# A change to a kernel

A Trainium2 kernel in raw Bass. Each change is traced through the code before it is run; then its result is given, and at the end why.

## The inputs

From the reference program:

~~~python
D_MODEL = 1024
BATCH = 1
SEQ = 2048
DEPTH = 1
N_META = 16
D_SSM = D_MODEL // 2
D_POOL = D_MODEL - D_SSM
SSM_GROUP = 16
SSM_GROUPS = D_SSM // SSM_GROUP
SSM_STATE = 64
POOL_WINDOWS = (2, 4, 8, 16)
POOL_GROUPS = len(POOL_WINDOWS)
POOL_GROUP_DIM = D_POOL // POOL_GROUPS
D_FF = ((8 * D_MODEL // 3 + 255) // 256) * 256
STEP_MIN = 1e-3
STEP_MAX = 1e-1
EPS = 1e-6
_first_inputs = first_inputs
_narrow_inputs = first_inputs
CHUNK = 64
D_MIX = D_MODEL
D_ATT = D_MIX // 2
N_ATT_HEADS = 8
ATT_HEAD_DIM = D_ATT // N_ATT_HEADS
LEFT_CHUNKS = 8
BAND = (LEFT_CHUNKS + 1) * CHUNK
REL_CLIP = 128
D_GLA_V = D_MIX - D_ATT
N_GLA_HEADS = 4
D_GLA_K = D_GLA_V // 2
GLA_HEAD_K = D_GLA_K // N_GLA_HEADS
GLA_HEAD_V = D_GLA_V // N_GLA_HEADS
GLA_LOW_RANK = 16
GLA_TAU = 16.0
D_PLE = 256
LN_EPS = 1e-5
RMS_EPS = 1e-6
DEEPNORM_ALPHA = (2.0 * DEPTH) ** 0.25
DEEPNORM_BETA = (8.0 * DEPTH) ** -0.25
D_IN_PROJ = 4 * D_ATT + 2 * D_GLA_K + 2 * D_GLA_V + GLA_LOW_RANK
def setup_inputs(seed=0):
    out = dict(first_inputs(seed))
    for name, value in second_inputs(seed + 1).items():
        if name != "x":
            out[name + "_2"] = value
    return out
def setup_inputs(seed=0):
    import zlib
    import numpy as np
    out = dict(_drawn_inputs(seed))
    spreads = {}
    factors = {}
    for name, (base, spread) in spreads.items():
        noise = np.random.default_rng([zlib.crc32(name.encode()), seed]).standard_normal(out[name].shape)
        drawn = base * np.exp(spread * noise) if base else spread * noise
        out[name] = __import__('jax').numpy.asarray(drawn.astype(out[name].dtype))
    for name, factor in factors.items():
        out[name] = (out[name] * factor).astype(out[name].dtype)
    return out
~~~

## The kernel

This version passes the check below. Parts that the changes do not touch are left out, as marked.

~~~python
import math
from contextlib import ExitStack
import numpy as np
import concourse.bass as bass
from concourse import mybir
F32 = mybir.dt.float32
F32R = mybir.dt.float32r
U32 = mybir.dt.uint32
ALU = mybir.AluOpType
ACT = mybir.ActivationFunctionType
P = 128
D = 1024
KT = D // P
TOK = 2048
META = 16
NT = TOK // P
CH = 8
NCH = (TOK + META) // CH
MCH = META // CH
G, H, PS = 32, 16, 64
NQ = G // 2
W5 = 512
DFF = 2816
NJ = DFF // P
HALF = TOK // 2
HT = HALF // P
NWIN = 4
EPS = 1e-6
# ... lines 29 to 32 left out
AD = 64
# ... lines 34 to 46 left out
    def up(self):
        self.n += 1
        return self.sem, self.by
class Core:
    def __init__(self, nc, ctx, t):
# ... lines 52 to 54 left out
        self.banks = [ctx.enter_context(nc.psum_tensor(f"bank{i}", [P, 2, W5], F32))
# ... lines 56 to 67 left out
    def events(self, engine, n):
        return [self.event(engine) for _ in range(n)]
    def loads(self, n, queue="sp"):
        return [self.event(queue, 16) for _ in range(n)]
# ... lines 72 to 84 left out
    def sb(self, stack, name, shape, dt=F32, side=None):
        n = self.names[name] = self.names.get(name, 0) + 1
        return stack.enter_context(self.nc.sbuf_tensor(
            name if n == 1 else f"{name}_{n}", shape, dt, side=side))
    def quarter(self, i):
        plain = self.sb(self.ctx, f"quarter{i}", [P, 4, D], F32, "right")
        self.rounded.append(self.nc.alloc_sbuf_tensor_at(
            f"quarter{i}_rounded", [P, 4, D], F32R, offset=self.nc.sbuf_top))
        return plain
# ... lines 94 to 96 left out
    def bank(self, i):
        return self.banks[i // 2][:, i % 2, :]
# ... lines 99 to 110 left out
def turns(e, out, tiles, ident):
    for j, tile in enumerate(tiles):
        ins = e.transpose(out[:, j * P:(j + 1) * P], tile, ident[:, :])
    return ins
def spread(ap, n):
    return bass.AP(tensor=ap.tensor, offset=ap.offset, ap=[list(x) for x in ap.ap] + [[0, n]])
def low_part(e, lo, src, hi):
    return e.tensor_tensor(lo, src, hi.bitcast(F32), ALU.subtract)
def row_source(c, name, n=D):
    rows = c.t["rows"]
    return bass.AP(tensor=rows.tensor, offset=rows.offset + ROWS[name], ap=[[0, P], [1, n]])
def by_time(dram):
    return dram.rearrange("(b p s) d -> b s p d", b=2, s=CH)
def build(nc, t):
    ctx = ExitStack()
    with ctx:
        c = Core(nc, ctx, t)
        c.rs2 = c.sb(ctx, "rs2", [P, NT])
        c.h1 = c.scratch("h1", [TOK, D])
        c.h2 = c.scratch("h2", [TOK, D])
# ... lines 131 to 137 stand in the diff
                    u_grp = c.sb(keep_u, "u_grp", [P, 2, G, CH, H])
# ... lines 139 to 155 stand in the diff
    p1, p2, p3, p4 = tmps
    tt(p1, xr, yr, ALU.mult)
    tt(p2, xi, yi, ALU.mult)
# ... lines 159 to 165 left out
def input_projection(c, u_grp, vT, tab):
    t, bank, ident = c.t, c.bank, c.ident
    NX = 2
    TW = 32
    tiles = [-1] + list(range(NT))
    n_all = len(tiles)
    with ExitStack() as st:
# ... lines 173 to 194 left out
        squared, w_high, x_high, root, u_out, stepped, mags, sines = c.events("act", 8)
        (meta_zero, w_low, x_low, mean_sq, rstd, v_out, vT_out, dve_step, decay, angle,
         small_made) = c.events("dve", 11)
        x_turned, product, v_turned = c.events("pe", 3)
        def root_of(n):
            return max(n, 1)
        def sync(e):
            def fetch(n):
                i, r = n % NX, tiles[n]
                if r < 0:
                    e.wait_ge(*meta_zero(1))
                    e.dma_start(xr[0:META, i, :], t["meta_tokens"]).then_inc(*x_in[i].up())
                    return
                if n >= NX:
                    e.wait_ge(*squared(n - NX + 1))
                    e.wait_ge(*x_turned(2 * (n - NX) + 2))
                e.dma_start(xr[:, i, :], xv[r // CH, r % CH]).then_inc(*x_in[i].up())
# ... lines 212 to 235 left out
        def gpsimd(e):
# ... lines 237 to 267 left out
            while n < NCH:
# ... lines 269 to 272 left out
                for lo in range(1, m, TW):
                    hi = min(lo + TW, m)
# ... lines 275 to 299 left out
        def scalar(e):
            def turn(n):
                i, x2 = n % NX, n % 2
                e.wait_ge(*x_in[i](n // NX + 1))
                if n == 0:
                    e.wait_ge(*meta_zero(1))
                e.activation(junk[:, :], xr[:, i, :], ACT.Square,
                             accum_out=ss[:, n:n + 1]).then_inc(*squared.up())
                for g in range(2):
                    e.wait_ge(*x_turned(2 * n + g + 1))
                    if n >= 2:
                        e.wait_ge(*product(2 * (n - 2) + 2))
                    e.activation(xT_hi[:, x2, 4 * g:4 * g + 4, :],
                                 bank(g).rearrange("p (j c) -> p j c", j=4),
                                 ACT.Copy).then_inc(*x_high.up())
            for k in range(KT):
# ... lines 316 to 318 left out
                e.activation(w_hi[:, k, :], w_st[:, k % 2, :], ACT.Copy,
                             scale=c.col("g1", k)).then_inc(*w_high.up())
# ... lines 321 to 347 left out
        def vector(e):
            def turn(n):
                x2 = n % 2
                for g in range(2):
                    e.wait_ge(*x_high(2 * n + g + 1))
                    low_part(e, xT_lo[:, x2, 4 * g:4 * g + 4, :],
                             bank(g).rearrange("p (j c) -> p j c", j=4),
                             xT_hi[:, x2, 4 * g:4 * g + 4, :]).then_inc(*x_low.up())
# ... lines 356 to 408 left out
            for n in range(1, n_all + 2):
# ... lines 410 to 425 left out
                if n >= 2:
# ... lines 427 to 430 left out
                    else:
                        lo = META + (r // CH) * HALF + r % CH
# ... lines 433 to 446 left out
        def tensor(e):
            def turn(n):
                i = n % NX
                e.wait_ge(*x_in[i](n // NX + 1))
                if n == 0:
                    e.wait_ge(*meta_zero(1))
                    e.wait_ge(*ident_made(2))
                for g in range(2):
                    if n >= 1:
                        e.wait_ge(*x_low(2 * (n - 1) + g + 1))
                    turns(e, bank(g), [xr[:, i, k * P:(k + 1) * P] for k in range(4 * g, 4 * g + 4)],
                          ident).then_inc(*x_turned.up())
            def multiply(n):
# ... lines 460 to 464 left out
                for part in range(2):
                    cs, out = slice(part * W5, (part + 1) * W5), bank(2 + 2 * x2 + part)
                    for k in range(KT):
                        if n == 0 and part == 0:
                            e.wait_ge(*w_low(k + 1))
                        done = products(e, out, (xT_hi[:, x2, k, :], xT_lo[:, x2, k, :]),
                                        (w_hi[:, k, cs], w_lo[:, k, cs]), k == 0, k == KT - 1)
                    done.then_inc(*product.up())
            turn(0)
            for n in range(1, n_all + 2):
# ... lines 475 to 478 left out
                if n >= 2:
# ... lines 480 to 483 left out
                    turns(e, bank(6 + m % 2), [v_tok[:, m % 2, j * P:(j + 1) * P]
                                               for j in range(NWIN)], ident).then_inc(*v_turned.up())
        with c.nc.allow_non_contiguous_dma(reason="the meta tokens' 8192 values"):
            c.stage(sync=sync, gpsimd=gpsimd, scalar=scalar, vector=vector, tensor=tensor)
def ssm_steps(c, stack, early):
    stage = c.sb(early, "stage", [P, 2, D], F32, "right")
    return dict(Tc=c.sb(stack, "Tc", [P, NQ, NCH]), Ts=c.sb(stack, "Ts", [P, NQ, NCH]),
                rho=c.sb(stack, "rho", [P, NQ]), um8=c.sb(stack, "um8", [P, MCH, G]),
                small=c.sb(early, "tab_small", [P, 24, NQ], F32, "right"),
                pw=c.sb(early, "powers", [P, 2, NQ, CH + 1], F32, "right"), stage=stage,
# ... lines 494 to 500 stand in the diff
            Er=c.sb(st, "Er", [P, NQ, P]), Ei=c.sb(st, "Ei", [P, NQ, P]),
# ... lines 502 to 510 stand in the diff
    with ExitStack() as st:
        W = [c.sb(st, f"W{x}", [P, NQ, CH, H]) for x in "ri"]
        tmp = c.sb(st, "tab_tmp", [P, 4, HQ, CH, H])
# ... lines 514 to 658 left out
def ssm_run(c, tab, u_grp, g_tok):
    bank, ident = c.bank, c.ident
# ... lines 661 to 666 left out
        S = c.sb(st, "S_ring", [P, 3, 2, NS])
# ... lines 668 to 782 left out
def gate_and_pool(c, g_tok, vT, yT):
    t, bank, ident = c.t, c.bank, c.ident
    L = META + TOK
    with ExitStack() as st:
# ... lines 787 to 800 left out
        def scalar(e):
            for n in range(17):
                k, m = divmod(n, 4)
                if n < 16:
# ... lines 805 to 811 left out
                    e.activation(dst, bank(4 + m).rearrange("d (p s) -> d p s", s=CH), ACT.Copy,
                                 scale=c.col("pscale", k)).then_inc(*yp_out.up())
# ... lines 814 to 857 left out
        def tensor(e):
            for n in range(17):
                k, m = divmod(n, 4)
                if n < 16:
                    if n >= 2:
                        e.wait_ge(*gT_out(n - 1))
                    turns(e, bank(n % 2), [g_tok[:, r // CH, r % CH, k * P:(k + 1) * P]
                                           for r in range(4 * m, 4 * m + 4)],
                          ident).then_inc(*g_turned.up())
# ... lines 867 to 873 left out
                if n >= 1:
# ... lines 875 to 877 left out
                        e.wait_ge(*glu_in(1))
                    if m >= 2:
                        e.wait_ge(*sigm(m - 1))
# ... lines 881 to 889 stand in the diff
        w_st = c.sb(st, "wout_stage", [P, 2, D])
        y_hi = c.sb(st, "y_hi", [P, 2, KT, P], F32R)
        y_lo = c.sb(st, "y_lo", [P, 2, KT, P], F32R)
        sq = c.sb(st, "y_sq", [P, KT, P])
        s4 = c.sb(st, "y_sq4", [P, 2, 2, P])
        s2 = c.sb(st, "y_sq2", [P, 2, P])
        rs = c.sb(st, "rs_mix", [P, NT, 2])
        ones = c.sb(st, "ones_col", [P, 1])
# ... lines 898 to 914 stand in the diff
                e.dma_start(w_st[:, k % 2, :], t["w_out"][0, k * P:(k + 1) * P, :]).then_inc(
                    *w_in[k % 2].up())
                if k == 0:
# ... lines 918 to 923 stand in the diff
            e.memset(ones[:, :], 1.0).then_inc(*ones_made.up())
        def scalar(e):
            def split_y(n):
                i, src = n % 2, yT[:, :, n * P:(n + 1) * P]
                if n >= 2:
                    e.wait_ge(*product(4 * (n - 2) + 4))
                e.activation(y_hi[:, i], src, ACT.Copy).then_inc(*y_high.up())
                if n >= 1:
                    e.wait_ge(*sq4(n))
                e.activation(sq[:, :, :], src, ACT.Square).then_inc(*y_sq.up())
# ... lines 934 to 939 stand in the diff
                             scale=c.col("mixg", k)).then_inc(*w_high.up())
                if k == 0:
                    split_y(0)
                if k == 2:
                    root(0)
            for n in range(NT):
                x = n % NX
# ... lines 947 to 959 stand in the diff
                e.wait_ge(*y_high(n + 1))
                low_part(e, y_lo[:, i], src, y_hi[:, i]).then_inc(*y_low.up())
                four = sq[:, :, :].rearrange("p (m k) c -> p m k c", m=2)
                e.wait_ge(*y_sq(n + 1))
                e.tensor_tensor(s4[:, :, :, :], four[:, :, 0:2, :], four[:, :, 2:4, :],
                                ALU.add).then_inc(*sq4.up())
                e.wait_ge(*sq4(n + 1))
                if n >= 1:
                    e.wait_ge(*y_sum(n))
                e.tensor_tensor(s2[:, :, :], s4[:, :, 0, :], s4[:, :, 1, :], ALU.add).then_inc(
                    *sq2.up())
            def root(n):
                e.wait_ge(*y_sum(n + 1))
                e.tensor_scalar(rs[:, n, :], bank(7)[:, 0:2], 1.0 / W5, EPS, ALU.mult,
                                ALU.add).then_inc(*y_ms.up())
                e.wait_ge(*y_root(n + 1))
                e.reciprocal(rs[:, n, :], rs[:, n, :]).then_inc(*y_rstd.up())
            def add(n, part):
                x = n % NX
                for half in range(2):
                    k, cs = 4 * n + 2 * part + half, slice(half * W5, (half + 1) * W5)
                    e.wait_ge(*product(k + 1))
                    if part == 0 and half == 0:
                        e.wait_ge(*y_rstd(n + 1))
                        e.wait_ge(*x_in[x](n // NX + 1))
                    if part == 1:
                        e.wait_ge(*h1(k - 1))
                    e.scalar_tensor_tensor(
                        xr[:, x, cs], bank(k % NB), rs[:, n, part:part + 1], xr[:, x, cs],
                        ALU.mult, ALU.add).then_inc(*h1.up())
            for k in range(KT):
                e.wait_ge(*w_high(k + 1))
                e.scalar_tensor_tensor(
                    w_lo[:, k, :], w_st[:, k % 2, :], c.col("mixg", k), w_hi[:, k, :].bitcast(F32),
                    ALU.mult, ALU.subtract).then_inc(*w_low.up())
                if k == 0:
# ... lines 996 to 1012 stand in the diff
                if n == 0:
                    e.wait_ge(*ones_made(1))
                else:
                    e.wait_ge(*y_ms(n))
# ... lines 1017 to 1019 left out
                done.then_inc(*y_sum.up())
            def multiply(n, part):
                i = n % 2
                for half in range(2):
                    cnt, cs = 4 * n + 2 * part + half, slice(half * W5, (half + 1) * W5)
                    if half == 0 and part == 0:
                        e.wait_ge(*y_low(n + 1))
                    if cnt >= NB:
                        e.wait_ge(*h1(cnt - NB + 1))
                    for k in range(4 * part, 4 * part + 4):
                        if n == 0 and half == 0:
                            e.wait_ge(*w_low(k + 1))
# ... lines 1032 to 1040 stand in the diff
        c.stage(sync=sync, gpsimd=gpsimd, scalar=scalar, vector=vector, tensor=tensor)
class Leaving:
    def __init__(self, c, stack, acc):
        self.c, self.acc = c, acc
        self.gf, self.lg, self.lb = (c.sb(stack, f"row_{n}", [P, D])
                                     for n in ("gf", "lin_g", "lin_b"))
        self.junk = c.sb(stack, "h_junk", [P, D])
# ... lines 1048 to 1053 left out
    def events(self):
        c = self.c
        self.h_sq, self.h_root, self.h_n = c.events("act", 3)
        (self.h_gf, self.h_st, self.h_mv, self.h_eps, self.h_var, self.h_rl, self.h_shift,
         self.h_b) = c.events("dve", 8)
        self.h_g, = c.events("pool", 1)
        self.h2_st = c.loads(HT)
    def scalar(self, e, group, ready=None):
        acc = self.acc
# ... lines 1063 to 1076 left out
    def vector(self, e, group, rows_in):
        acc = self.acc
# ... lines 1079 to 1098 left out
        e.reciprocal(self.rl[:, ts_], ss).then_inc(*self.h_rl.up())
# ... lines 1100 to 1102 left out
    def gpsimd(self, e, group):
        acc = self.acc
        for i in range(4 * group, 4 * group + 4):
            e.wait_ge(*self.h_n(i + 1))
            e.tensor_tensor(acc[:, i, :], acc[:, i, :], self.lg[:, :], ALU.mult).then_inc(
                *self.h_g.up())
    def shift_out(self, e, group):
        acc = self.acc
        for i in range(4 * group, 4 * group + 4):
            e.wait_ge(*self.h_g(i + 1))
            e.tensor_tensor(acc[:, i, :], acc[:, i, :], self.lb[:, :], ALU.add).then_inc(
                *self.h_b.up())
    def store(self, e, half, group):
        for i in range(4 * group, 4 * group + 4):
            e.wait_ge(*self.h_b(i + 1))
            e.dma_start(self.h2v[half, i], self.acc[:, i, :]).then_inc(*self.h2_st[i].up())
# ... lines 1119 to 1131 stand in the diff
        wd_hi = c.sb(st, "down_hi", [P, D], F32R)
        wd_lo = c.sb(st, "down_lo", [P, D], F32R)
        f_hi = c.sb(st, "ff_hi", [P, 2, HALF], F32R)
        f_lo = c.sb(st, "ff_lo", [P, 2, HALF], F32R)
        sil, ff = (x[:, 3, :].rearrange("p (a b) -> p a b", a=2) for x in quarters)
        gate = t["w_gate"][0].rearrange("(k p) f -> p k f", p=P)
        up = t["w_up"][0].rearrange("(k p) f -> p k f", p=P)
        h1v = by_time(c.h1[:, :])
        g2_in, rows_in, gu_in, down_in = c.loads(4)
        h1_in, acc_in = c.loads(3), c.loads(HT)
        n_high, gu_high, d_high, silu, f_high = c.events("act", 5)
        scaled, n_low, gu_low, d_low, mult, f_low, added = c.events("dve", 7)
# ... lines 1144 to 1182 stand in the diff
                e.dma_start(row[:, :], row_source(c, name)).then_inc(*rows_in.up())
            for J in range(LAST + 1):
                if J >= 1:
                    load_down(J)
                if J + 2 <= LAST:
# ... lines 1188 to 1209 stand in the diff
            for i in range(HT):
                e.wait_ge(*acc_in[i](2))
        def gpsimd(e):
            leave.gpsimd(e, 0)
            leave.gpsimd(e, 1)
# ... lines 1215 to 1226 stand in the diff
            def split_down(J):
                e.wait_ge(*down_in(J + 1))
                if J >= 1:
                    e.wait_ge(*down_mm(8 * (J - 1) + 8))
                e.activation(wd_hi[:, :], wst[:, 2, :], ACT.Copy).then_inc(*d_high.up())
            def gate_up(J, nh):
                e.wait_ge(*gu_mm(4 * J + 2 * nh + 1))
                if J >= 1:
                    e.wait_ge(*mult(2 * (J - 1) + nh + 1))
                e.activation(sil[:, nh, :], bank(2 * nh), ACT.Silu).then_inc(*silu.up())
                e.wait_ge(*mult(2 * J + nh + 1))
                if J >= 2:
# ... lines 1239 to 1248 stand in the diff
                if J + 1 <= LAST:
                    split_gate_up(J + 1)
                if J == NJ:
                    for i in range(HT):
                        turn(1, i)
                if J in (NJ, NJ + 1):
                    leave.scalar(e, J - NJ, lambda i: added(8 * (NJ - 1) + i + 1))
                if J <= LAST:
# ... lines 1257 to 1278 stand in the diff
                low_part(e, wd_lo[:, :], wst[:, 2, :], wd_hi[:, :]).then_inc(*d_low.up())
            def gate_up(J, nh):
                cs = slice(nh * W5, (nh + 1) * W5)
                e.wait_ge(*silu(2 * J + nh + 1))
                e.wait_ge(*gu_mm(4 * J + 2 * nh + 2))
                e.tensor_tensor(ff[:, nh, :], sil[:, nh, :], bank(2 * nh + 1), ALU.mult).then_inc(
                    *mult.up())
                e.wait_ge(*f_high(2 * J + nh + 1))
                low_part(e, f_lo[:, J % 2, cs], ff[:, nh, :], f_hi[:, J % 2, cs]).then_inc(
                    *f_low.up())
            def add(J, m):
                pair = pair_of(J, m)
                if J % NJ == 0:
                    e.wait_ge(*acc_in[m](J // NJ + 1))
# ... lines 1293 to 1315 stand in the diff
                    leave.vector(e, J - NJ, rows_in)
                if J <= LAST:
                    gate_up(J, 0)
                    if J == NJ + 1:
                        leave.shift_out(e, 1)
                    gate_up(J, 1)
                    if J == NJ:
                        leave.shift_out(e, 0)
                if J >= 1 and J != NJ:
                    for m in range(HT):
                        add(J - 1, m)
        def pair_of(J, m):
# ... lines 1328 to 1358 stand in the diff
                if m == 0:
                    e.wait_ge(*d_low(J + 1))
                if m % 4 == 0:
# ... lines 1362 to 1364 left out
                elif m == 2:
                    e.wait_ge(*mult(2 * (J + 1) + 1) if J < LAST else added(8 * (J - 1) + 6))
                elif J:
                    e.wait_ge(*added(8 * (J - 1) + 7 + m))
                for nh in range(2):
                    cs = slice(nh * W5, (nh + 1) * W5)
# ... lines 1371 to 1378 stand in the diff
                        turn(1, m)
                        down(J - 1, m)
                if J <= LAST:
                    gate_up(J, 0)
                    gate_up(J, 1)
                if J >= 1 and J != NJ:
                    for m in range(HT):
# ... lines 1386 to 1396 left out
def gla_order():
# ... lines 1398 to 1400 left out
    for half, t0, dt in ((0, 30.0, 1.6), (1, 86.5, 0.82)):
        def turn(j):
            return t0 + 2 * dt * j
# ... lines 1404 to 1430 left out
def project(c, leave, quarters, first):
    t, bank, banks, ident = c.t, c.bank, c.banks, c.ident
# ... lines 1433 to 1439 left out
    with ExitStack() as st:
# ... lines 1441 to 1443 left out
        wst = c.sb(st, "pw_stage", [P, 2, 2, W5])
# ... lines 1445 to 1476 left out
        h_turned, product, kd_turned, kv_mm, within_mm, o_mm = c.events("pe", 6)
        consts, gated = c.events("pool", 2)
        leave.events()
        heads = [c.across("sp") for _ in range(2)]
# ... lines 1481 to 1683 left out
        def scalar(e):
            for what, *at in order():
                if what == "weights":
                    n, piece = at
                    ks = slice(2 * piece, 2 * piece + 2)
# ... lines 1689 to 1708 left out
                elif what == "product":
# ... lines 1710 to 1713 left out
                    scale = -0.125 if name == "q" else 0.125 if name == "gqk" and m < 4 else 1.0
# ... lines 1715 to 1717 left out
                    e.activation(o_sb[0:rows, cnt % 2, :], bank(bank_of["product", n, m])[0:rows, :],
                                 ACT.Silu if name in ("ag", "gg") else ACT.Copy,
                                 scale=scale).then_inc(*out.up())
# ... lines 1721 to 1774 left out
        def vector(e):
            for what, *at in order():
                if what == "weights":
                    n, piece = at
                    ks = slice(2 * piece, 2 * piece + 2)
# ... lines 1780 to 2008 left out
    bank, banks, ident = c.bank, c.banks, c.ident
# ... lines 2010 to 2020 left out
        S = quarters[3][:, 2:4, :].rearrange("p a b -> p (a b)")[:, 0:3 * BAND_W].rearrange(
            "p (i w) -> p i w", w=BAND_W)
# ... lines 2023 to 2033 left out
        low0, ends, maxed, ET_low, recip, summed, scaled = c.events("dve", 7)
# ... lines 2035 to 2117 left out
            def split_first(n):
                ns, ms = slice(n * W5, (n + 1) * W5), slice(4 * n, 4 * n + 4)
                e.wait_ge(*src_landed(0))
                e.activation(k_hi[:, 0, ns], k_src[:, ns], ACT.Copy).then_inc(*high0.up())
                e.activation(q_st[:, 0, ns], q_src[:, ns], ACT.Copy).then_inc(*high0.up())
                e.wait_ge(*v_landed(0))
                e.activation(v_hl[:, 0, ms, :, 0, :], v_src[:, ms, :, :], ACT.Copy).then_inc(
                    *high0.up())
# ... lines 2126 to 2197 left out
            def split_first(n):
                ns, ms, low = slice(n * W5, (n + 1) * W5), slice(4 * n, 4 * n + 4), slice(AD, P)
                e.wait_ge(*high0(3 * n + 1))
                low_part(e, k_lo[:, 0, ns], k_src[:, ns], k_hi[:, 0, ns]).then_inc(*low0.up())
                e.wait_ge(*high0(3 * n + 2))
                low_part(e, q_st[low, 0, ns], q_src[low, ns], q_st[low, 0, ns]).then_inc(*low0.up())
                e.wait_ge(*high0(3 * n + 3))
                low_part(e, v_hl[:, 0, ms, :, 1, :], v_src[:, ms, :, :],
                         v_hl[:, 0, ms, :, 0, :]).then_inc(*low0.up())
# ... lines 2207 to 2298 left out
    t, bank, ident = c.t, c.bank, c.ident
# ... lines 2300 to 2342 left out
        m_high, r_high, p_high, w_high, sigm, root, normed = c.events("act", 7)
        (m_low, r_low, p_low, w_low, r_mixed, biased, gated, r_gated, stats, mv_made, ms_made, rstd,
         shift, last_scaled, last_shifted) = c.events("dve", 15)
        scaled, shifted = c.events("pool", 2)
# ... lines 2347 to 2362 left out
            def fetch(n):
                fetch_mix(n)
                fetch_r(n)
                fetch_p(n)
# ... lines 2367 to 2636 left out
~~~

## The check

Each version is built for the chip and then run in the instruction-level simulator with its race detector on. The run must end, and the outputs must be finite and agree with the reference within bounds. A version can fail by a data race, a semaphore race, a deadlock, NaN or inf, wrong values, a read of memory that it has not written, or a refusal by the build. The simulator fills memory that was never written with NaN and refuses most reads of bytes that still belong to an earlier tile.

## Change 1, to the kernel above

~~~diff
--- before.py
+++ after.py
@@ -131,7 +131,7 @@
         c.u_meta = c.scratch("u_meta", [META, W5])
         c.ident = c.sb(ctx, "ident", [P, P])
         c.cols = c.sb(ctx, "cols", [P, t["cols"].shape[1]])
-        with ExitStack() as right:
+        with ExitStack() as keep_n:
             with ExitStack() as left:
                 vT = c.sb(left, "vT", [P, NWIN, META + TOK])
                 with ExitStack() as keep_u:
@@ -139,17 +139,19 @@
                     early = keep_u.enter_context(ExitStack())
                     tab = ssm_steps(c, keep_u, early)
                     input_projection(c, u_grp, vT, tab)
-                    g_tok = ssm(c, right, u_grp, tab, early)
-                yT = c.sb(right, "yT", [P, KT, TOK], side="right")
+                    quarters, g_tok = ssm(c, u_grp, tab, early)
+                yT = c.sb(keep_n, "yT", [P, KT, TOK], side="right")
+                n2 = nc.alloc_sbuf_tensor_at("n2_rounded", [P, KT, 2, 2, W5], F32R,
+                                             offset=nc.sbuf_top)
                 gate_and_pool(c, g_tok, vT, yT)
-            w_out_stage(c, yT)
-        quarters = [c.quarter(i) for i in range(2)]
-        with ExitStack() as keep:
-            acc = c.sb(keep, "ff_acc", [P, HT, D])
-            leave = Leaving(c, keep, acc)
-            first = feed_forward(c, leave, acc, quarters)
-            quarters += [c.quarter(i) for i in (2, 3)]
-            p, heads = project(c, leave, quarters, first)
+            with ExitStack() as keep:
+                w_out_stage(c, yT, n2, quarters)
+                acc = c.sb(keep, "ff_acc", [P, HT, D])
+                leave = Leaving(c, keep, acc)
+                first = feed_forward(c, leave, acc, quarters, n2)
+                keep_n.close()
+                quarters += [c.quarter(i) for i in (2, 3)]
+                p, heads = project(c, leave, quarters, first)
         begun = band_attention(c, p, quarters, heads)
         output_block(c, quarters, begun)
 def complex_product(tt, outr, outi, xr, xi, yr, yi, tmps, done=None):
@@ -494,7 +496,7 @@
                 bc=stage[:, 0, :].rearrange("p (i q h) -> p i q h", i=4, h=H),
                 bbz=[stage[:, 1, W5 * x:W5 * (x + 1)].rearrange("p (q c) -> p q c", c=2 * H)
                      for x in range(2)])
-def ssm(c, right, u_grp, tab, early):
+def ssm(c, u_grp, tab, early):
     with ExitStack() as st:
         tab.update(
             Vr=c.sb(st, "Vr", [P, NQ, (CH + 1) * H]), Vi=c.sb(st, "Vi", [P, NQ, (CH + 1) * H]),
@@ -502,9 +504,10 @@
             M=c.sb(st, "M_intra", [P, G, P]))
         ssm_tables(c, tab)
         early.close()
-        g_tok = c.sb(right, "g_tok", [P, 2, CH, W5], F32, "right")
+        quarters = [c.quarter(i) for i in range(2)]
+        g_tok = c.nc.alloc_sbuf_tensor_at("g_tok", [P, 2, CH, W5], F32, offset=c.nc.sbuf_top)
         ssm_run(c, tab, u_grp, g_tok)
-    return g_tok
+    return quarters, g_tok
 def ssm_tables(c, tab):
     t, bank, ident = c.t, c.bank, c.ident
     HQ = NQ // 2
@@ -881,9 +884,9 @@
                     e.matmul(bank(2 + m % 2), gw[:, m // 4, :], gT[:, m % 2, :], start=True,
                              stop=True).then_inc(*glu_mm.up())
         c.stage(sync=sync, scalar=scalar, vector=vector, tensor=tensor)
-def w_out_stage(c, yT):
-    t, bank = c.t, c.bank
-    NX, NB = 3, 7
+def w_out_stage(c, yT, n2, quarters):
+    t, bank, ident = c.t, c.bank, c.ident
+    NX, NB = 3, 5
     with ExitStack() as st:
         w_hi = c.sb(st, "wout_hi", [P, KT, D], F32R)
         w_lo = c.sb(st, "wout_lo", [P, KT, D], F32R)
@@ -898,17 +901,28 @@
         xr = c.sb(st, "x_res", [P, NX, D])
         rs2 = c.rs2[:, :]
         xv, hv = by_time(t["x"][0]), by_time(c.h1[:, :])
+        slots = [quarters[0][:, i, :] for i in range(4)] + [quarters[1][:, 2, :]]
+        g2 = quarters[1][:, 3, :]
+        slot_of = (0, 1, 2, 3, 0, 1, 2, 4)
         w_in, x_in, h1_st = c.loads(2), c.loads(NX), c.loads(NX, "act")
+        z_in = c.loads(5)
+        g2_in, gu_in = c.loads(2)
         ones_made, = c.events("pool", 1)
-        w_high, y_high, y_sq, y_root, h1_sq, n2_root = c.events("act", 6)
-        w_low, y_low, sq4, sq2, y_ms, y_rstd, h1, n2_ms, n2_rstd = c.events("dve", 9)
-        y_sum, product = c.events("pe", 2)
+        w_high, y_high, y_sq, y_root, h1_sq, n2_root, n_high = c.events("act", 7)
+        (w_low, y_low, sq4, sq2, y_ms, y_rstd, h1, n2_ms, n2_rstd, scaled,
+         n_low) = c.events("dve", 11)
+        y_sum, product, z_turned = c.events("pe", 3)
+        n2_at = {5: slice(0, 4), 10: slice(4, 8), NT: slice(8, NT)}
         def sync(e):
             def fetch(n):
                 if n >= NX:
                     e.wait_ge(*h1_sq(n - NX + 1))
                     e.wait_ge(*h1_st[n % NX](n // NX))
                 e.dma_start(xr[:, n % NX, :], xv[n // CH, n % CH]).then_inc(*x_in[n % NX].up())
+            def again(i):
+                if i >= 4:
+                    e.wait_ge(*z_turned(2 * (i - 4) + 2))
+                e.dma_start(slots[slot_of[i]], hv[0, i]).then_inc(*z_in[slot_of[i]].up())
             for k in range(KT):
                 if k >= 2:
                     e.wait_ge(*w_low(k - 1))
@@ -918,6 +932,17 @@
                     fetch(0)
             for n in range(1, NT):
                 fetch(n)
+                if 3 <= n < 7:
+                    again(n - 3)
+                if n == 7:
+                    e.dma_start(g2, row_source(c, "g2")).then_inc(*g2_in.up())
+                if n in (9, 10):
+                    w = t[("w_gate", "w_up")[n - 9]][0].rearrange("(k p) f -> p k f", p=P)
+                    e.dma_start(quarters[1][:, n - 9, :].rearrange("p (k f) -> p k f", f=P),
+                                w[:, :, 0:P]).then_inc(*gu_in.up())
+                if 11 <= n < 15:
+                    again(n - 7)
+            e.wait_ge(*gu_in(2))
             for x in range(NX):
                 e.wait_ge(*h1_st[x]((NT - x + NX - 1) // NX))
         def gpsimd(e):
@@ -934,6 +959,17 @@
             def root(n):
                 e.wait_ge(*y_ms(n + 1))
                 e.activation(rs[:, n, :], rs[:, n, :], ACT.Sqrt).then_inc(*y_root.up())
+            def root_h1(n):
+                e.wait_ge(*n2_ms(n2_ms.n))
+                e.activation(rs2[:, n2_at[n]], rs2[:, n2_at[n]], ACT.Sqrt).then_inc(*n2_root.up())
+            def turn(i):
+                for g in range(2):
+                    e.wait_ge(*z_turned(2 * i + g + 1))
+                    if i == 0 and g == 0:
+                        e.wait_ge(*y_low(8))
+                    e.activation(n2[:, 4 * g:4 * g + 4, 0, 0, i * P:(i + 1) * P],
+                                 bank(5 + g).rearrange("p (j c) -> p j c", j=4),
+                                 ACT.Copy).then_inc(*n_high.up())
             for k in range(KT):
                 e.wait_ge(*w_in[k % 2](k // 2 + 1))
                 e.activation(w_hi[:, k, :], w_st[:, k % 2, :], ACT.Copy,
@@ -947,13 +983,16 @@
                 if n + 1 < NT:
                     split_y(n + 1)
                     root(n + 1)
+                if n in n2_at:
+                    root_h1(n)
+                if 8 <= n < 12:
+                    turn(n - 8)
                 e.wait_ge(*h1(4 * n + 4))
                 e.wait_ge(*(h1_sq(n) if n else w_low(KT)))
                 e.activation(w_st[:, 0, :], xr[:, x, :], ACT.Square,
                              accum_out=rs2[:, n:n + 1]).then_inc(*h1_sq.up())
                 e.dma_start(hv[n // CH, n % CH], xr[:, x, :]).then_inc(*h1_st[x].up())
-            e.wait_ge(*n2_ms(1))
-            e.activation(rs2, rs2, ACT.Sqrt).then_inc(*n2_root.up())
+            root_h1(NT)
         def vector(e):
             def split_y(n):
                 i, src = n % 2, yT[:, :, n * P:(n + 1) * P]
@@ -996,17 +1035,46 @@
                     split_y(0)
                 if k == 2:
                     root(0)
+            def mean_h1(n):
+                e.wait_ge(*h1_sq(n2_at[n].stop))
+                e.tensor_scalar(rs2[:, n2_at[n]], rs2[:, n2_at[n]], 1.0 / D, EPS, ALU.mult,
+                                ALU.add).then_inc(*n2_ms.up())
+            def root_h1(n):
+                e.wait_ge(*n2_root(n2_ms.n))
+                e.reciprocal(rs2[:, n2_at[n]], rs2[:, n2_at[n]]).then_inc(*n2_rstd.up())
+            def scale(i):
+                z = slots[slot_of[i]]
+                e.wait_ge(*z_in[slot_of[i]](2 if 4 <= i < 7 else 1))
+                if i % 4 == 0:
+                    e.wait_ge(*n2_rstd(i // 4 + 1))
+                    e.wait_ge(*g2_in(1))
+                e.scalar_tensor_tensor(z, z, rs2[:, i:i + 1], g2, ALU.mult,
+                                       ALU.mult).then_inc(*scaled.up())
+            def turn(i):
+                for g in range(2):
+                    e.wait_ge(*n_high(2 * i + g + 1))
+                    ks, cs = slice(4 * g, 4 * g + 4), slice(i * P, (i + 1) * P)
+                    low_part(e, n2[:, ks, 0, 1, cs], bank(5 + g).rearrange("p (j c) -> p j c", j=4),
+                             n2[:, ks, 0, 0, cs]).then_inc(*n_low.up())
             for n in range(NT):
                 if n + 1 < NT:
                     split_y(n + 1)
+                if n in n2_at:
+                    mean_h1(n)
                 add(n, 0)
                 if n + 1 < NT:
                     root(n + 1)
+                if n in n2_at:
+                    root_h1(n)
+                if 6 <= n < 10:
+                    scale(n - 6)
+                if 8 <= n < 12:
+                    turn(n - 8)
+                if n >= 12:
+                    scale(n - 8)
                 add(n, 1)
-            e.wait_ge(*h1_sq(NT))
-            e.tensor_scalar(rs2, rs2, 1.0 / D, EPS, ALU.mult, ALU.add).then_inc(*n2_ms.up())
-            e.wait_ge(*n2_root(1))
-            e.reciprocal(rs2, rs2).then_inc(*n2_rstd.up())
+            mean_h1(NT)
+            root_h1(NT)
         def tensor(e):
             def root(n):
                 e.wait_ge(*sq2(n + 1))
@@ -1032,9 +1100,19 @@
                         done = products(e, bank(cnt % NB), (y_hi[:, i, k, :], y_lo[:, i, k, :]),
                                         (w_hi[:, k, cs], w_lo[:, k, cs]), k % 4 == 0, k % 4 == 3)
                     done.then_inc(*product.up())
+            def turn(i):
+                e.wait_ge(*scaled(i + 1))
+                if i:
+                    e.wait_ge(*n_low(2 * i))
+                for g in range(2):
+                    turns(e, bank(5 + g), [slots[i][:, k * P:(k + 1) * P]
+                                           for k in range(4 * g, 4 * g + 4)],
+                          ident).then_inc(*z_turned.up())
             root(0)
             for n in range(NT):
                 multiply(n, 0)
+                if 8 <= n < 12:
+                    turn(n - 8)
                 multiply(n, 1)
                 if n + 1 < NT:
                     root(n + 1)
@@ -1119,13 +1197,11 @@
 def first_weights(t, piece):
     c0 = BLOCKS[0][1]
     return t["w_in_2"][0].rearrange("(k p) c -> p k c", p=P)[:, 2 * piece:2 * piece + 2, c0:c0 + W5]
-def feed_forward(c, leave, acc, quarters):
+def feed_forward(c, leave, acc, quarters, n2):
     t, bank, banks, ident = c.t, c.bank, c.banks, c.ident
     LAST = 2 * NJ - 1
     with ExitStack() as st:
         g2 = c.sb(st, "row_g2", [P, D])
-        n_hi = c.sb(st, "n2_hi", [P, KT, HALF], F32R)
-        n_lo = c.sb(st, "n2_lo", [P, KT, HALF], F32R)
         z, wst = (x[:, 0:3, :] for x in quarters)
         wg_hi = c.sb(st, "gate_up_hi", [P, 2, 2, D], F32R)
         wg_lo = c.sb(st, "gate_up_lo", [P, 2, 2, D], F32R)
@@ -1144,39 +1220,37 @@
         z_turned, gu_mm, down_mm = c.events("pe", 3)
         leave.events()
         first = [c.across("sp") for _ in range(5)]
-        per_slot = (3, 3, 2)
+        def nth(half, i):
+            return 4 + i if half else i - 4
+        def halves(i):
+            cs = slice(i % 4 * P, (i % 4 + 1) * P)
+            return n2[:, :, i // 4, 0, cs], n2[:, :, i // 4, 1, cs]
+        def turned(half, i, g):
+            return bank((0 if half else 4) + 2 * (i % 2) + g)
+        def split_gu(J):
+            return J + 2
         def js(J):
             return slice(J % NJ * P, (J % NJ + 1) * P)
         def sync(e):
-            def fetch(half, i):
+            def fetch(i):
                 x = i % 3
-                if i >= 3:
-                    e.wait_ge(*z_turned(16 * half + 2 * (i - 3) + 2))
-                elif half:
-                    e.wait_ge(*z_turned(2 * (6, 7, 5)[x] + 2))
-                e.dma_start(z[:, x, :], h1v[half, i]).then_inc(*h1_in[x].up())
+                e.wait_ge(*z_turned(2 * (nth(1, i - 3) if i >= 3 else x) + 2))
+                e.dma_start(z[:, x, :], h1v[1, i]).then_inc(*h1_in[x].up())
             def load_gate_up(J):
-                if J:
-                    e.wait_ge(*gu_low(J))
+                e.wait_ge(*gu_low(split_gu(J - 1)))
                 for m, w in enumerate((gate, up)):
                     e.dma_start(wst[:, m, :].rearrange("p (k f) -> p k f", f=P),
                                 w[:, :, js(J)]).then_inc(*gu_in.up())
             def load_down(J):
-                if J:
-                    e.wait_ge(*d_low(J))
+                e.wait_ge(*(d_low(J) if J else z_turned(8)))
                 e.dma_start(wst[:, 2, :], t["w_down"][0, js(J), :]).then_inc(*down_in.up())
             def load_acc(half, i):
                 if half:
                     e.wait_ge(*leave.h2_st[i](1))
                 e.dma_start(acc[:, i, :], h1v[half, i]).then_inc(*acc_in[i].up())
-            e.dma_start(g2[:, :], row_source(c, "g2")).then_inc(*g2_in.up())
-            for i in range(3):
-                fetch(0, i)
-            load_gate_up(0)
-            for i in range(3, HT):
-                fetch(0, i)
             load_gate_up(1)
             load_down(0)
+            e.dma_start(g2[:, :], row_source(c, "g2")).then_inc(*g2_in.up())
             for i in range(HT):
                 load_acc(0, i)
             for name, row in (("gf", leave.gf), ("lin_g", leave.lg), ("lin_b", leave.lb)):
@@ -1188,22 +1262,22 @@
                     load_gate_up(J + 2)
                 if J == NJ - 1:
                     for i in range(3):
-                        fetch(1, i)
+                        fetch(i)
                 if J == NJ:
                     for i in range(3, HT):
-                        fetch(1, i)
+                        fetch(i)
                 if J in (NJ, NJ + 1):
                     leave.store(e, 0, J - NJ)
                     for i in range(4 * (J - NJ), 4 * (J - NJ) + 4):
                         load_acc(1, i)
                 if J == NJ + 4:
                     e.wait_ge(*leave.h2_st[0](1))
-                    e.wait_ge(*z_turned(32))
+                    e.wait_ge(*z_turned(24))
                     e.dma_start(z[:, 2, :], c.h2[0:P, :]).then_inc(*first[4].up())
                     for piece in (2, 3):
                         e.dma_start(z[:, piece - 2, :].rearrange("p (k c) -> p k c", k=2),
                                     first_weights(t, piece)).then_inc(*first[piece].up())
-            e.wait_ge(*gu_low(LAST + 1))
+            e.wait_ge(*gu_low(split_gu(LAST)))
             for piece in range(2):
                 e.dma_start(wst[:, piece, :].rearrange("p (k c) -> p k c", k=2),
                             first_weights(t, piece)).then_inc(*first[piece].up())
@@ -1215,12 +1289,14 @@
         def scalar(e):
             def turn(half, i):
                 for g in range(2):
-                    e.wait_ge(*z_turned(16 * half + 2 * i + g + 1))
-                    e.activation(n_hi[:, 4 * g:4 * g + 4, i * P:(i + 1) * P],
-                                 bank(2 * (i % 2) + g).rearrange("p (j c) -> p j c", j=4),
+                    e.wait_ge(*z_turned(2 * nth(half, i) + g + 1))
+                    e.activation(halves(i)[0][:, 4 * g:4 * g + 4, :],
+                                 turned(half, i, g).rearrange("p (j c) -> p j c", j=4),
                                  ACT.Copy).then_inc(*n_high.up())
+            def split_first(m):
+                e.activation(wg_hi[:, 0, m], wst[:, m], ACT.Copy).then_inc(*gu_high.up())
             def split_gate_up(J):
-                e.wait_ge(*gu_in(2 * J + 2))
+                e.wait_ge(*gu_in(2 * J))
                 if J >= 2:
                     e.wait_ge(*gu_mm(4 * (J - 2) + 4))
                 e.activation(wg_hi[:, J % 2], wst[:, 0:2], ACT.Copy).then_inc(*gu_high.up())
@@ -1239,10 +1315,12 @@
                     e.wait_ge(*down_mm(8 * (J - 2) + 8))
                 e.activation(f_hi[:, J % 2, nh * W5:(nh + 1) * W5], ff[:, nh, :],
                              ACT.Copy).then_inc(*f_high.up())
-            for i in range(HT):
-                turn(0, i)
-                if i == 2:
-                    split_gate_up(0)
+            split_first(0)
+            turn(0, 4)
+            turn(0, 5)
+            split_first(1)
+            turn(0, 6)
+            turn(0, 7)
             for J in range(LAST + 2):
                 if J >= 1:
                     split_down(J - 1)
@@ -1257,22 +1335,24 @@
                     gate_up(J, 0)
                     gate_up(J, 1)
         def vector(e):
-            def scale(half, i):
-                x, r = i % 3, half * HT + i
-                e.wait_ge(*h1_in[x](half * per_slot[x] + i // 3 + 1))
-                if r == 0:
+            def scale(i):
+                x, r = i % 3, HT + i
+                e.wait_ge(*h1_in[x](i // 3 + 1))
+                if i == 0:
                     e.wait_ge(*g2_in(1))
                 e.scalar_tensor_tensor(z[:, x, :], z[:, x, :], c.rs2[:, r:r + 1], g2[:, :],
                                        ALU.mult, ALU.mult).then_inc(*scaled.up())
             def turn(half, i):
                 for g in range(2):
-                    e.wait_ge(*n_high(16 * half + 2 * i + g + 1))
-                    ks, cs = slice(4 * g, 4 * g + 4), slice(i * P, (i + 1) * P)
-                    low_part(e, n_lo[:, ks, cs],
-                             bank(2 * (i % 2) + g).rearrange("p (j c) -> p j c", j=4),
-                             n_hi[:, ks, cs]).then_inc(*n_low.up())
+                    e.wait_ge(*n_high(2 * nth(half, i) + g + 1))
+                    hi, lo = (x[:, 4 * g:4 * g + 4, :] for x in halves(i))
+                    low_part(e, lo, turned(half, i, g).rearrange("p (j c) -> p j c", j=4),
+                             hi).then_inc(*n_low.up())
+            def split_first(m):
+                e.wait_ge(*gu_high(m + 1))
+                low_part(e, wg_lo[:, 0, m], wst[:, m], wg_hi[:, 0, m]).then_inc(*gu_low.up())
             def split_gate_up(J):
-                e.wait_ge(*gu_high(J + 1))
+                e.wait_ge(*gu_high(split_gu(J)))
                 low_part(e, wg_lo[:, J % 2], wst[:, 0:2], wg_hi[:, J % 2]).then_inc(*gu_low.up())
             def split_down(J):
                 e.wait_ge(*d_high(J + 1))
@@ -1293,23 +1373,22 @@
                 e.wait_ge(*down_mm(8 * J + m + 1))
                 both = acc[:, m, :].rearrange("p (a b) -> p a b", a=2)
                 e.tensor_tensor(both, both, banks[pair][:, :, :], ALU.add).then_inc(*added.up())
-            scale(0, 0)
-            for i in range(HT):
-                if i + 1 < HT:
-                    scale(0, i + 1)
-                turn(0, i)
-                if i == 2:
-                    split_gate_up(0)
+            split_first(0)
+            turn(0, 4)
+            turn(0, 5)
+            split_first(1)
+            turn(0, 6)
+            turn(0, 7)
             for J in range(LAST + 2):
                 if J >= 1:
                     split_down(J - 1)
                 if J + 1 <= LAST:
                     split_gate_up(J + 1)
                 if J == NJ:
-                    scale(1, 0)
+                    scale(0)
                     for m in range(HT):
                         if m + 1 < HT:
-                            scale(1, m + 1)
+                            scale(m + 1)
                         turn(1, m)
                         add(J - 1, m)
                 if J in (NJ, NJ + 1):
@@ -1328,31 +1407,42 @@
             return (2, 3)[m % 2] if J == NJ - 1 else (2, 3, 0)[m % 3]
         def tensor(e):
             def turn(half, i):
-                e.wait_ge(*scaled(8 * half + i + 1))
-                if i >= 2:
-                    e.wait_ge(*n_low(16 * half + 2 * (i - 2) + 2))
+                tile = z[:, i % 3, :] if half else (z[:, 0], z[:, 1], z[:, 2], wst[:, 2])[i - 4]
+                if half:
+                    e.wait_ge(*scaled(i + 1))
+                if i >= (2 if half else 6):
+                    e.wait_ge(*n_low(2 * nth(half, i - 2) + 2))
                 elif half:
                     e.wait_ge(*added(8 * (NJ - 2) + 6) if i == 0 else mult(2 * (NJ - 1) + 2))
                 for g in range(2):
-                    turns(e, bank(2 * (i % 2) + g), [z[:, i % 3, k * P:(k + 1) * P]
-                                                     for k in range(4 * g, 4 * g + 4)],
+                    turns(e, turned(half, i, g), [tile[:, k * P:(k + 1) * P]
+                                                  for k in range(4 * g, 4 * g + 4)],
                           ident).then_inc(*z_turned.up())
             def gate_up(J, nh):
-                i, cs = J % 2, slice(nh * W5, (nh + 1) * W5)
-                if nh == 0:
-                    e.wait_ge(*gu_low(J + 1))
-                if J % NJ == 0:
-                    e.wait_ge(*n_low(16 * (J // NJ) + (14, 16)[nh]))
+                i = J % 2
+                if nh == 0 and J:
+                    e.wait_ge(*gu_low(split_gu(J)))
+                if J == 0:
+                    if nh == 1:
+                        e.wait_ge(*n_low(8))
+                elif J == NJ:
+                    e.wait_ge(*n_low(2 * nth(1, 6 + nh) + 2))
                 else:
                     e.wait_ge(*mult(2 * (J - 1) + nh + 1))
                     if nh == 0 and J >= 2 and J != NJ + 1:
                         e.wait_ge(*added(8 * (J - 2) + 6))
                 for m in range(2):
+                    if J == 0 and nh == 0:
+                        e.wait_ge(*gu_low(m + 1))
                     contraction(
                         e, bank(2 * nh + m),
                         [(wg_hi[:, i, m, k * P:(k + 1) * P], wg_lo[:, i, m, k * P:(k + 1) * P])
                          for k in range(KT)],
-                        [(n_hi[:, k, cs], n_lo[:, k, cs]) for k in range(KT)]).then_inc(*gu_mm.up())
+                        [(n2[:, k, nh, 0, :], n2[:, k, nh, 1, :])
+                         for k in range(KT)]).then_inc(*gu_mm.up())
+                    if J == 0 and nh == 0 and m == 0:
+                        turn(0, 6)
+                        turn(0, 7)
             def down(J, m):
                 i, d, rows = J % 2, pair_of(J, m), slice(m * P, (m + 1) * P)
                 ring = 2 if J == NJ - 1 else 3
@@ -1371,8 +1461,8 @@
                     done = products(e, bank(2 * d + nh), (f_hi[:, i, rows], f_lo[:, i, rows]),
                                     (wd_hi[:, cs], wd_lo[:, cs]), True, True)
                 done.then_inc(*down_mm.up())
-            for i in range(HT):
-                turn(0, i)
+            turn(0, 4)
+            turn(0, 5)
             for J in range(LAST + 2):
                 if J == NJ:
                     for m in range(HT):
~~~

### Trace

1. Hunks in order.
 - build: `keep_n` replaces `right`; `n2` is placed at `nc.sbuf_top` right after `yT`; `keep_n.close()` comes before quarters 2 and 3.
 - ssm: quarters 0 and 1 are allocated, and `g_tok` is placed at `sbuf_top` over them.
 - w_out_stage setup: NB goes 7 to 5; five slots in the quarters; new semaphores z_in, g2_in, gu_in, n_high, scaled, n_low, z_turned; `n2_at` groups.
 - w_out sync: `again`, the g2 load, two weight loads.
 - w_out scalar: `root_h1` in three groups, `turn` into n2.
 - w_out vector: `mean_h1`, `root_h1`, `scale`, `turn`.
 - w_out tensor: `turn` into banks 5 and 6.
 - feed_forward: n_hi and n_lo become n2; tiles 4 to 7 are turned into banks 4 to 7; gu counts use `J + 2`; the first-half loads are removed.

2. Space. g_tok is 2*8*512*4 = 32 KiB, the size of the two quarters it covers. n2 is 8*2*2*512*4 = 64 KiB, the size of yT, so it covers exactly yT. In w_out the left side holds 32+32+8+8+8+4+2+1+12 = 107 KiB (109568 bytes), plus 132 for rs and ones. The right side is 98304. ident and rs2 add 576. That is 208580 bytes plus `cols`, against about 208 KiB usable. `cols` has no printed width, but feed_forward is of similar size (60 local, 48 for acc and leave rows, 96 right) and only swaps 64 KiB for 64 KiB. Nothing printed overflows.

3. Right-side order. `early.close()` precedes the quarters, yT comes after them, and `keep_n.close()` pops yT before quarters 2 and 3. Last in, first out holds.

4. Does n2 overwrite yT while it is still read? `n2[:, k, 0, 0, ...]` covers token columns 0 to 511 of plane k, and `n2[:, k, 0, 1, ...]` covers 512 to 1023, that is tiles 0 to 7. Turns 0 to 3 touch only nh = 0. The first write waits `y_low(8)`, so the vector reads of tiles 0 to 7 are over. The scalar Squares of those tiles were covered by the `sq4(n)` wait in `split_y(8)`. Closed.

5. Does `again(i)` read h1 before it is stored? At n = 3, `fetch(3)` waits `h1_st[0](1)`, the store of tile 0, and then `again(0)` runs. At n = 6, `h1_st[0](2)` covers tile 3. At n = 11 to 14, tiles 4 to 7 were already covered by fetches up to n = 10. Slot reuse for i = 4 to 6 waits `z_turned(2*(i-4)+2)`. Tile 7 goes to slot 4, unused before. `scale` waits count 2 for i = 4 to 6 and count 1 otherwise, which matches. Closed.

6. PSUM. Products use banks 0 to 4 with `h1(cnt - NB + 1)`, turns use 5 and 6, and the sum uses 7. `turn(i)` on tensor waits `scaled(i + 1)` and `n_low(2 * i)`, so vector has finished banks 5 and 6. Closed.

7. The rs2 handshake. Vector does `mean_h1(5)`: it waits `h1_sq(4)`, writes `rs2[:, 0:4]` and raises n2_ms with `up()`. Scalar must then take the root after that increment. Its line is:
 `e.wait_ge(*n2_ms(n2_ms.n))`
 Which number is `n2_ms.n`? `up()` shows `self.n += 1`, a Python counter raised when an instruction is built. Only the vector function calls `n2_ms.up()`. Scalar's own increments are to `n2_root`.

8. The value at scalar's trace. The stage call lists `sync, gpsimd, scalar, vector, tensor`. The body of `stage` is left out. If it builds in that order, scalar is built whole before vector, and `n2_ms.n` is 0 in all three calls. The wait is then for zero increments and always passes. If vector were built first, the value would be 3 in all three calls: scalar at n = 5 would wait for a third increment that follows `root_h1(5)` on vector, which waits for `n2_root(1)`, a deadlock. No whole-function order gives 1, 2, 3.

9. Vector's own line `e.wait_ge(*n2_root(n2_ms.n))` is sound: its own `up()` calls have made n 1, 2, 3 there. The removed scalar line was `n2_ms(1)`, a literal, so the old code did not depend on build order.

10. Following the zero case at n = 5. Scalar finished the Square of tile 4 and the next split and root, then runs Sqrt in place on `rs2[:, 0:4]` with no effective wait. Vector, after `h1_sq(4)`, runs `tensor_scalar` in place on the same four columns. Does any other wait order them? Before its `root_h1(5)`, scalar waits `y_ms(7)` inside `root(6)`. Vector's `root(6)` is built in its n = 5 trip, after `mean_h1(5)` and `add(5, 0)`.

11. That corrects the plain reading of step 10: `y_ms(7)` comes later than `mean_h1(5)` on vector, so for n = 5 and n = 10 a chain through a later vector instruction does exist. The Trainium skill calls VectorE a strict FIFO with a pipeline drain, but warns that the drain does not make written data visible without a semaphore. Whether the detector credits that chain is doubtful. The last group has no such chain.

12. Last group, n = NT: `rs2[:, 8:16]`. Scalar runs Square of tile 15 with `accum_out=rs2[:, 15:16]`, issues the store, then `root_h1(NT)` with a wait for zero. Vector `mean_h1(NT)` waits `h1_sq(16)`, raised by that same Square, and then writes `rs2[:, 8:16]`. Scalar's Sqrt reads and writes the same columns, and no wait on scalar after `h1(64)` names anything vector does later. The two are unordered. The Sqrt also reads column 15 right after the Square wrote it with no wait, close to the stale accumulator case the Trainium skill's VectorE page measured for ScalarE (there the next op used it as its `scale` operand, here it is the input). On the likely schedule the Sqrt goes first, so the scale would be wrong too, but the race is met first.

13. feed_forward. `turn(0, 4..7)` gives z_turned 1 to 8 and `nth(1, i)` = 4+i ends at 24, matching `z_turned(24)`. gu_low has 2 first counts, then `J + 2`; `gu_in(2 * J)` is 2 at J = 1. Tensor runs turns 4 and 5, the m = 0 product, turns 6 and 7, then waits `gu_low(2)`; vector and scalar take the turns in the same order, with `split_first(1)` before turns 6 and 7. No cycle.

14. Weighing. Space, slots and feed_forward counts close. The wait `n2_ms(n2_ms.n)` in scalar cannot have the right value under either build order. In the order that the stage call lists, it orders nothing and leaves `rs2[:, 8:16]` touched by ScalarE and VectorE unordered on every schedule; the other order would deadlock. The forecast is a data race on rs2 at the end of w_out_stage, if not earlier.

Verdict before the run: it fails with a data race (chance of passing: 6 in 100).

### Result

The version failed with a data race.

~~~text
RaceCondition: Single-core race (core 0)
READ(rs2) without proper synchronization with prior op WRITE(rs2) which is Activation instruction #325, but this READ is only synchronized with Activation instructions through #323.
Prior Instruction I-4138 : ACT Activation wait:S[act_step18]>=49 out=[dt.float32@wout_stage_set:[[2048, 128], [1, 1024]], dt.float32@rs2_set+15:[[16, 128], [1, 1]]] in=[dt.float32@x_res_set:[[3072, 128], [1, 1024]], 0, 1, 0] func=ActivationFunctionType.Square  update:S[act_step18]++1
Current Instruction I-4141 : ACT Activation wait:S[dve_step27]>=33 out=[dt.float32@rs2_set+8:[[16, 128], [1, 8]]] in=[dt.float32@rs2_set+8:[[16, 128], [1, 8]], 0, 1, 0] func=ActivationFunctionType.Sqrt  update:S[act_step11]++1
~~~

## Trying a fix

Step 12's fault, with step 8's zero: I-4141, the Sqrt on `rs2_set+8`, waits `dve_step27` at 33, likely its starting value, so Square I-4138 (#325), writing `rs2_set+15`, is unordered before it. Scalar's wait needs counts 1, 2, 3 from a counter that scalar itself raises.

~~~diff
--- before.py
+++ after.py
@@ -961,5 +961,5 @@
                 e.activation(rs[:, n, :], rs[:, n, :], ACT.Sqrt).then_inc(*y_root.up())
             def root_h1(n):
-                e.wait_ge(*n2_ms(n2_ms.n))
+                e.wait_ge(*n2_ms(n2_root.n + 1))
                 e.activation(rs2[:, n2_at[n]], rs2[:, n2_at[n]], ACT.Sqrt).then_inc(*n2_root.up())
             def turn(i):
~~~

Only scalar raises `n2_root`, so its three waits become `n2_ms(1)`, `n2_ms(2)` and `n2_ms(3)`. The third follows `h1_sq(16)`, which orders Square and vector's mean before the Sqrt. No cycle appears: each `mean_h1` precedes vector's wait on `n2_root`. The vector line keeps its own counter, already 1, 2, 3. The remaining risk is a later fault in `feed_forward`, whose recounted `n_low`, `gu_low` and `z_turned` totals agree. Chance of passing: 85 in 100.

The patched version passed the check.

The run confirms that the wait was the fault and that no later one fails the check; the patched version was not run on a chip. It cures the fault: the Sqrt now follows vector's mean, as the change intended, and no overlap that was safe is given up. "Scalar's wait needs counts 1, 2, 3 from a counter that scalar itself raises" is too narrow: literal counts would also do. The starting value was a marked guess.

## Why change 1 failed

A count read from `.n` says how many `up()` calls have been built so far, so it fits a wait only where the waiting function raises that counter itself, in step with the awaited one, or where exactly the raiser's calls that the wait is for are built already. The rule comes from `up()` and the removed code: there the literal `n2_ms(1)` protected the single Sqrt whatever the build order.

A chip would very likely be harmed: the Trainium skill's VectorE page measured a ScalarE accumulator output read stale when the next op used it as its `scale` operand (here it is the input), and here the Sqrt may also precede the mean and EPS step, spoiling the scales of tiles 8 to 15 (not run).

The trace in hindsight. The forecast was right, by the right cause. Steps 7 and 8 decided it, and step 12 named the reported pair: "The Sqrt also reads column 15 right after the Square wrote it with no wait". Step 14 put the ScalarE and VectorE pair in front; that one is equally unordered but is not the pair reported. Step 8 rested on the left-out body of `stage`; the result speaks for scalar being built before vector, since its deadlock branch did not occur. Step 11's doubt is largely settled: for n = 5, `y_ms(7)` orders the Sqrt after `mean_h1(5)`, and the report names the last group. The space, slot and feed_forward closures agree with the patched version, which keeps those lines and passes.

To carry over. When a wait's target is computed from a build-time counter such as `n2_ms.n`, check which engine's function raises that counter and whether it is built before or after the waiter; a counter that the waiting function raises itself, in step with the awaited one, gives the right count. Check the last group separately, as in earlier groups a wait on a later instruction of the other engine may hide the fault.
